# A change to a kernel

A Trainium2 kernel in raw Bass. Each change is traced through the code before it is run; then its result is given, and at the end why.

## The inputs

From the reference program:

~~~python
D_MODEL = 1024
BATCH = 1
SEQ = 128
DEPTH = 1
DEC_BATCH = 1
DEC_SEQ = 512
PAST_LEN = 128
GRID_W = 64
RMS_EPS = 1e-6
S5_WIDTH = D_MODEL // 2
S5_GROUP = 16
S5_GROUPS = S5_WIDTH // S5_GROUP
S5_STATE = 64
HG_HEADS = 4
HG_DK = 128
HG_DV = (D_MODEL // 2) // HG_HEADS
HG_WIDTH = HG_HEADS * HG_DV
HG_KW = HG_HEADS * HG_DK
HG_CHUNK = 64
N_EXPERTS = 16
N_GROUPS = 4
EXPERTS_PER_GROUP = N_EXPERTS // N_GROUPS
TOP_K = 2
D_FF = D_MODEL
MOE_BLOCK = 128
IN_COLS = S5_WIDTH + 3 * HG_KW + 2 * HG_WIDTH + 2 * D_MODEL
IN_SPLITS = (S5_WIDTH, S5_WIDTH + HG_KW, S5_WIDTH + 2 * HG_KW, S5_WIDTH + 3 * HG_KW,
             S5_WIDTH + 3 * HG_KW + HG_WIDTH, S5_WIDTH + 3 * HG_KW + 2 * HG_WIDTH,
             S5_WIDTH + 3 * HG_KW + 2 * HG_WIDTH + D_MODEL)
kernel_name = 'hybrid_s5_hgrn2_moe_diffusion_step'
~~~

The reference program's inputs, by name, type and shape:

~~~text
x_prompt: float32 [1, 128, 1024]
x_sample: float32 [1, 512, 1024]
state_s5_re: float32 [1, 1, 2, 32, 64]
state_s5_im: float32 [1, 1, 2, 32, 64]
state_hg: float32 [1, 1, 2, 4, 128, 128]
c: float32 [1, 1024]
c_ctx: float32 [1024]
w_ada: float32 [1, 1024, 6144]
b_ada: float32 [1, 6144]
norm1_w: float32 [1, 1024]
norm2_w: float32 [1, 1024]
w_in: float32 [1, 1024, 5120]
s5_lam_re: float32 [1, 2, 32, 64]
s5_lam_im: float32 [1, 2, 32, 64]
s5_log_step: float32 [1, 2, 32]
s5_b_re: float32 [1, 32, 64, 16]
s5_b_im: float32 [1, 32, 64, 16]
s5_c_re: float32 [1, 32, 16, 64]
s5_c_im: float32 [1, 32, 16, 64]
s5_d: float32 [1, 32, 16]
s5_w_glu: float32 [1, 512, 512]
s5_b_glu: float32 [1, 512]
hg_lb_logits: float32 [1, 2, 512]
hg_norm_w: float32 [1, 512]
w_br_s5: float32 [1, 512, 1024]
w_br_hg: float32 [1, 512, 1024]
w_out: float32 [1, 1024, 1024]
router_w: float32 [1024, 16]
router_b: float32 [16]
moe_w_gate: float32 [1, 16, 1024, 1024]
moe_w_up: float32 [1, 16, 1024, 1024]
moe_w_down: float32 [1, 16, 1024, 1024]
norm_f_w: float32 [1024]
~~~

## The kernel

This version passes the check below. Parts that the changes do not touch are left out, as marked.

~~~python
import numpy as np
import concourse.bass as bass
from concourse import mybir
from contextlib import ExitStack
F32 = mybir.dt.float32
I32 = mybir.dt.int32
U8 = mybir.dt.uint8
ALU = mybir.AluOpType
ACT = mybir.ActivationFunctionType
AX = mybir.AxisListType
P = 128
D = 1024
KD = D // P
SAMPLE = 512
# ... lines 15 to 17 left out
CH = TOK // P
SCH = SAMPLE // P
EPS = 1e-6
BLK = 8
NB = TOK // BLK
# ... lines 23 to 30 left out
HEADS = 4
LEVELS = 7
TINY = 2.0 ** -60
EXPERTS, EGROUPS, EPG = 16, 4, 4
MB = 64
OVER = (2 * TOK - EXPERTS) // MB
NBLK = EXPERTS + OVER
X_ROWS = (NBLK + 2) * MB
Y_ROWS = NBLK * MB
DFF = 1024
KF = DFF // P
# ... lines 42 to 46 left out
GRP = 4
K_STEP = 10
SMALL = {}
_at = 0
# ... lines 51 to 57 stand in the diff
CONST = {"ident": (0, 128), "ones": (128, 128), "before": (256, 128), "reset_f": (384, 640), "reset_b": (1024, 640),
         "lower": (1664, 16), "eps": (1680, 1), "select": (1682, 2)}
CONST_COLS = 1696
def hybrid_step(nc, x_t, x_rows, pos_rows, small, const, masks, stream, w_out, norm_f, hg_state, router_w,
                w_gate, w_up, w_down, y_rows, s5_new, hg_new):
    ctx = ExitStack()
    with ctx:
        def sem(name):
            return ctx.enter_context(nc.semaphore(name))
        base = nc.sbuf_base
        base = (base + 63) // 64 * 64
        def at(name, offset, shape, dt=F32):
            return nc.alloc_sbuf_tensor_at(name, shape, dt, offset=base + offset)
# ... lines 71 to 100 left out
        ring0 = top[0]
# ... lines 102 to 150 left out
        diag = at("row_diag", qs0 + 33280, [P, 2, 512])
        a2_row = at("scale2_row", pool0, [P, 2, D])
        b2_row = at("shift2_row", pool0 + 8192, [P, 2, D])
        wo = at("w_out_sb", pool0 + 30720, [P, KD, D])
        xp = at("x_and_pos", pool0 + 63488, [P, 2, 2, D])
        x2 = at("x2", small_end, [P, CH, D])
# ... lines 157 to 168 stand in the diff
        ada_rows2 = [at(f"ada_rows2_{i}", w0 + 2048 * i, [P, GRP * P]) for i in range(3)]
        ada_rows2 += [ada_rows, ada_rows2[0]]
        rt = at("router_tiles", gone, [P, 24, CH * EXPERTS])
        rcmp = at("router_compare", gone + 24 * 320, [P, 2, CH * EXPERTS * EPG])
        rint = at("router_ints", gone + 24 * 320 + 2560, [P, 80], I32)
        rms2 = at("row_rms", gone + 24 * 320 + 2560 + 320, [P, 8 * CH])
        rw = at("router_w_sb", gone + 24 * 320 + 2560 + 512, [P, KD, EXPERTS])
        assert gone + 24 * 320 + 2560 + 512 + 512 <= small_end
        w_slot = [at(f"expert_w{s}", end - (s + 1) * 4096, [P, KD, P]) for s in range(3 * KF)]
        x_blk = at("x_block", qs0, [P, D])
        x_blk_t = at("x_block_t", qs0 + 4096, [P, KD, MB])
        act_t = at("act_t", qs0 + 8192, [P, KF, MB])
        y_blk = at("y_block", qs0 + 12288, [P, 512])
        silu = at("silu_tmp", qs0 + 16384, [P, 2, MB])
# ... lines 183 to 185 left out
        ps = ctx.enter_context(nc.psum_tensor("ps", [P, 8, 512], F32))
        def pair(job):
            n = job % 3
            return ps[:, 2 * n:2 * n + 2, 0:HALF]
        def pair_flat(job):
            n = job % 3
            return ps[:, 2 * n:2 * n + 2, :]
        def bank(job):
            return ps[:, 6 + job % 2, :]
        u_dram = nc.dram_tensor("u_scratch", [4, P, BLK, NB], F32, kind="Internal").ap()
        g_dram = nc.dram_tensor("g_scratch", [GROUPS, GC, BLK, NB], F32, kind="Internal").ap()
        x_sorted = nc.dram_tensor("x_sorted", [X_ROWS, D], F32, kind="Internal").ap()
# ... lines 198 to 211 left out
        x_scattered = sem("x_scattered")
        gu_in = [sem(f"gu_in{s}") for s in range(KF)]
        dn_in = [sem(f"dn_in{s}") for s in range(KF)]
        route_ready = sem("route_ready")
# ... lines 216 to 225 left out
        zeroed = sem("zeroed")
# ... lines 227 to 237 left out
        x_blk_in = sem("x_blk_in")
        y_copied = sem("y_copied")
        y_free = sem("y_free")
        xt_done = sem("xt_done")
        y_stored = sem("y_stored")
# ... lines 243 to 248 stand in the diff
        step_ready = sem("step_ready")
        lb_sub = sem("lb_sub")
        lb_exp = sem("lb_exp")
# ... lines 252 to 262 left out
        for_dve = sem("for_dve")
        node_ready = sem("node_ready")
        dve_took = sem("dve_took")
# ... lines 266 to 293 left out
        for name, count in (("ada1a", 3), ("ss1", 1), ("ada1b", 1), ("u", 4), ("q", 4), ("gt", 8), ("x", 8), ("ff", 4), ("fb", 4), ("v", 5),
                            ("y", 4), ("ada2", 5), ("glu", 4), ("kt", 10), ("fill", 8), ("head", 9), ("gate", 12), ("h2t", 10)):
            A[name] = n
            n += count
# ... lines 298 to 304 stand in the diff
            a, m = SMALL[name]
            return sm[:, a:a + m]
        def con(name):
            a, m = CONST[name]
            return cst[:, a:a + m]
        def bc(ap, axis, m):
            shape = list(ap.shape)
            return ap.unsqueeze(axis).broadcast_to(tuple(shape[:axis] + [m] + shape[axis:]))
        ident, ones = con("ident"), con("ones")
        TOTAL, DEST = NBLK, NBLK + 1
        START = DEST + 2 * CH
        EXPERT = START + EXPERTS
        IN_MERGE = 12
# ... lines 318 to 322 left out
            return A["head"] + HEAD_JOBS.index(f"G{n}") if n < 4 else A["gate"] + n - 4
        def squares_job(c):
            return A["head"] + HEAD_JOBS.index(f"S{c}")
# ... lines 326 to 332 stand in the diff
            return A["fill"] + 2 * i
        def g_job(i):
            return A["fill"] + 2 * i + 1
        def node_job(s, c):
            return V["node"] + s * CH + c + min(4, (s + 1) // 3)
# ... lines 338 to 343 left out
        def _(sp):
            sp.dma_start(sm[:, :], small).then_inc(small_in, 16)
            sp.dma_start(x_tt[:, :, :], x_t).then_inc(x_in, 16)
            for s in range(RING):
                sp.dma_start(ring[:, s, :, :], stream[s, :, :, :]).then_inc(tile_in[s], 16)
                if s == 1:
                    sp.dma_start(cst[:, :], const).then_inc(const_in, 16)
            sp.dma_start(mask_f[:, :, :], masks).then_inc(masks_in, 16)
            with sp.Fori(1, TILES // RING) as i:
                for s in range(RING):
                    sp.wait_ge(tile_used, i * RING + (s - RING + 1))
                    sp.dma_start(ring[:, s, :, :], stream[bass.ds(i * RING + s, 1), :, :, :]
                                 .rearrange("a p k c -> p (a k) c")).then_inc(tile_in[s], 16)
            for t in range(TILES // RING * RING, TILES):
                sp.wait_ge(tile_used, t - RING + 1)
                sp.dma_start(ring[:, t % RING, :, :], stream[t, :, :, :]).then_inc(tile_in[t % RING], 16)
            sp.wait_ge(y_hg_ready, CH)
            sp.dma_start(wo[:, :, :], w_out).then_inc(wo_in, 16)
            sp.wait_ge(hg_out, 32)
            for c in range(2):
                sp.dma_start(xp[:, c, 0, :], x_rows[c, :, :]).then_inc(xp_in[c], 16)
                sp.dma_start(xp[:, c, 1, :], pos_rows[c, :, :]).then_inc(xp_in[c], 16)
            sp.wait_ge(tile_used, TILES)
            sp.dma_start(nf_row[:, :], norm_f[0:1, :].partition_broadcast(P)).then_inc(norm_f_in, 16)
            for c in range(2, CH):
                sp.wait_ge(x2_ready, c - 1)
                sp.dma_start(xp[:, c % 2, 0, :], x_rows[c, :, :]).then_inc(xp_in[c % 2], 16)
                if c < SCH:
                    sp.dma_start(xp[:, c % 2, 1, :], pos_rows[c, :, :]).then_inc(xp_in[c % 2], 16)
            sp.wait_ge(h2_ready, CH)
# ... lines 374 to 383 stand in the diff
                b = sp.value_load(rint[0:1, bass.ds(n + START, 1)], min_val=0, max_val=NBLK)
                e = sp.value_load(rint[0:1, bass.ds(n + EXPERT, 1)], min_val=0, max_val=EXPERTS - 1)
                for f in range(KF):
                    sp.wait_ge(gu_done, b * KF + (f + 1))
                    sp.dma_start(w_slot[3 * f][:, :, :], w_gate[bass.ds(e, 1), f, :, :, :]
                                 .rearrange("a p k c -> p (a k) c")).then_inc(gu_in[f], 16)
                    sp.dma_start(w_slot[3 * f + 1][:, :, :], w_up[bass.ds(e, 1), f, :, :, :]
                                 .rearrange("a p k c -> p (a k) c")).then_inc(gu_in[f], 16)
                for f in range(KF):
                    sp.wait_ge(down_done, b * KF + (f + 1))
                    sp.dma_start(w_slot[3 * f + 2][:, :, :], w_down[bass.ds(e, 1), f, :, :, :]
                                 .rearrange("a p k c -> p (a k) c")).then_inc(dn_in[f], 16)
            for c in range(CH):
                sp.wait_ge(fin_ready, c + 1)
                sp.dma_start(y_rows[c, :, :], fin[c][:, :]).then_inc(out_done, 16)
            sp.wait_ge(out_done, 16 * CH)
            sp.wait_ge(s5_out, 16)
        def dest(c, j):
            return rint[:, DEST + CH * j + c:DEST + 1 + CH * j + c]
# ... lines 403 to 408 left out
        ZEROED = 16 * ((X_ROWS + P - 1) // P + (OVER * MB + P - 1) // P - 2)
        @block.gpsimd
        def _(pool):
            steps = [0]
            def done(ins):
                steps[0] += 1
                ins.then_inc(pool_step, 1)
                pool.wait_ge(pool_step, steps[0])
# ... lines 417 to 427 left out
            for r in range(0, X_ROWS, P):
                n = min(P, X_ROWS - r)
                pool.dma_start(x_sorted[r:r + n, :].rearrange("r (h d) -> r h d", h=2), bc(zero[0:n, :], 1, 2))\
                    .then_inc(zeroed, 16)
            for r in range(EXPERTS * MB, Y_ROWS, P):
                n = min(P, Y_ROWS - r)
                pool.dma_start(y_sorted[r:r + n, :].rearrange("r (h d) -> r h d", h=2), bc(zero[0:n, :], 1, 2))\
                    .then_inc(zeroed if r < Y_ROWS - 2 * P else y_stored, 16)
            pool.wait_ge(zeroed, ZEROED)
# ... lines 437 to 457 left out
            pool.wait_ge(zeroed, ZEROED)
            pool.wait_ge(dest_ready, 1)
            pool.wait_ge(h2_ready, CH)
            for c in range(CH):
                for j in range(2):
                    pool.indirect_dma_start(out=x_sorted, out_offset=bass.IndirectOffsetOnAxis(ap=dest(c, j), axis=0),
                                            in_=h2[:, c, :], in_offset=None).then_inc(x_scattered, 16)
            pool.wait_ge(route_ready, 1)
            pool.sem_inc(y_copied, 1)
            blocks = pool.value_load(rint[0:1, TOTAL:TOTAL + 1], min_val=EXPERTS, max_val=NBLK)
            with pool.Fori(0, NBLK) as i:
                with pool.If(i < blocks):
# ... lines 470 to 472 left out
                    for half in range(2):
                        pool.dma_start(y_sorted[bass.ds(i * MB, MB), 512 * half:512 * half + 512],
                                       y_blk[MB * half:MB * half + MB, :]).then_inc(y_stored, 16)
                pool.nop()
            pool.wait_ge(y_stored, blocks * 32 + 32)
# ... lines 478 to 485 left out
        def _(act):
# ... lines 487 to 491 left out
            nc.scalar.activation(lt[:, 2, :], par("log_step"), ACT.Exp).then_inc(step_ready, 1)
            act.wait_ge(lb_sub, 1)
            nc.scalar.activation(lb[:, :], lb[:, :], ACT.Exp).then_inc(lb_exp, 1)
            def take(job, out, func, src=None, **kw):
                act.wait_ge(for_act, job + 1)
                nc.scalar.activation(out, pair(job) if src is None else src, func, **kw).then_inc(act_took, 1)
# ... lines 498 to 527 left out
            for n in range(8):
                d, ri, half = n // 4, n // 2 % 2, n % 2
# ... lines 530 to 532 left out
            for n in range(8):
                d, ri, half = n // 4, n // 2 % 2, n % 2
                job = A["x"] + n
                c0 = d * 32 + ri * PAIRS + 8 * half
                src = pair(job).rearrange("p a (i b) -> p a i b", b=NB)
# ... lines 538 to 580 left out
            for n in range(10):
                d, c = divmod(n, CH)
                if n == CH:
                    act.wait_ge(for_dve, V["kv"] + 4)
                job = A["kt"] + n
                take(job, kd_t[:, c, :, :].rearrange("p h d -> p (h d)"), ACT.Copy, pair_flat(job)[:, 0, :])
            for n in range(len(STEPS)):
                exp_in_place(3 + n)
                if n % 3 == 1 and n < 12:
                    i = n // 3
                    act.wait_ge(for_dve, (V["ada2"] if i == 0 else end_job(i - 1)) + 1)
# ... lines 592 to 599 left out
            def square_o(c):
                act.wait_ge(for_dve, V["o"] + c + 1)
                nc.scalar.activation(o_sq[:, c % 2, :, :], bank(V["o"] + c).rearrange("p (h t) -> p h t", h=HEADS),
                                     ACT.Square).then_inc(osq_ready, 1)
            def rstd_o(*chunks):
                for c in chunks:
                    if c >= 2:
                        act.wait_ge(dve_took, V["o"] + c - 1)
# ... lines 608 to 629 left out
            for n in range(4, 2 * KD):
                act.wait_ge(dve_took, br_job(n - 4, 1) + 1)
                take_gate(n)
            def square2(c):
                act.wait_ge(x2_ready, c + 1)
                nc.scalar.activation(h2[:, c, :], x2[:, c, :], ACT.Square, accum_out=rms2[:, c:c + 1])\
# ... lines 636 to 645 left out
            def take_logit(c):
                job = h2_job("L", c)
                take(job, rt[:, 0, EXPERTS * c:EXPERTS * c + EXPERTS], ACT.Copy, pair_flat(job)[:, 0, 0:EXPERTS])
# ... lines 649 to 658 left out
            take_h2(3)
            take_logit(2)
            take_h2(4)
            take_logit(3)
# ... lines 663 to 679 stand in the diff
                        act.wait_ge(gu_done, i * KF + f + 1)
                        nc.scalar.activation(silu[:, f % 2, :], ps[:, f % 2, 0:MB], ACT.Silu).then_inc(silu_ready, 1)
                    act.wait_ge(xt_done, i + 2)
# ... lines 683 to 689 stand in the diff
                    .then_inc(fss_sum, 1)
                act.wait_ge(fss_sum, c + 1)
                nc.scalar.activation(rms2[:, 24 + c:25 + c], rms2[:, 16 + c:17 + c], ACT.Sqrt, scale=1.0 / D, bias=eps)\
                    .then_inc(fss_ready, 1)
        @block.vector
        def _(dve):
# ... lines 696 to 702 left out
            def done(ins):
                note(ins)
                settle()
            def took(ins, job):
                ins.then_inc(dve_took, 1)
                dve.wait_ge(dve_took, job + 1)
            def pos_add():
                xs = x_tt[:, :, 0:SAMPLE].rearrange("p k (r c) -> p k r c", c=64)
                row = bc(par("pos_row").rearrange("p (k r) -> p k r", r=8), 3, 64)
                col = bc(par("pos_col").rearrange("p (k c) -> p k c", c=64), 2, 8)
                for k in range(4):
                    vec.tensor_tensor(xs[:, k, :, :], xs[:, k, :, :], row[:, k, :, :], ALU.add)
                    last = vec.tensor_tensor(xs[:, 4 + k, :, :], xs[:, 4 + k, :, :], col[:, k, :, :], ALU.add)
                last.then_inc(x_ready, 1)
            def norm2(c):
# ... lines 718 to 720 left out
                done(vec.scalar_tensor_tensor(h2[:, c, :], x2[:, c, :], rms2[:, 8 + c:9 + c], a2_row[:, cv, :],
                                                    ALU.mult, ALU.mult))
                vec.tensor_tensor(h2[:, c, :], h2[:, c, :], b2_row[:, cv, :], ALU.add).then_inc(h2_ready, 1)
# ... lines 724 to 732 left out
            vec.tensor_tensor(lb[:, :], par("lb_logits"), par("lb_logits"), ALU.subtract).then_inc(lb_sub, 1)
# ... lines 734 to 736 left out
            li = par("lam_im")
            done(vec.tensor_scalar(lr, par("lam_re"), -1e-4, None, ALU.min))
# ... lines 739 to 802 left out
            def vectors(job, j0, count):
                dve.wait_ge(for_dve, job + 1)
                bias = bc(par("b_ada")[:, j0:j0 + count], 2, 2)
                src = bank(job)[:, 0:2 * count].rearrange("p (j v) -> p j v", v=2)
# ... lines 807 to 840 left out
            def take_kernels():
                for n in range(4):
                    job = V["k"] + n
                    dve.wait_ge(for_dve, job + 1)
                    src = bank(job).rearrange("p (j d c) -> p j d c", j=2, d=2)
# ... lines 846 to 915 left out
            for m in range(4):
                dve.wait_ge(act_took, A["glu"] + m + 1)
                out = y_s5[:, m, :].rearrange("p (b t) -> p t b", t=BLK)
                src = g_t[:, m, :].rearrange("p (t b) -> p t b", t=BLK)
                gate = sig_glu[:, :, :].rearrange("p a n -> p (a n)").rearrange("p (t b) -> p t b", t=BLK)
                vec.tensor_tensor(out, src, gate, ALU.mult).then_inc(glu_used, 1)
# ... lines 922 to 936 left out
            for n in range(8):
# ... lines 938 to 940 left out
                dve.wait_ge(for_dve, job + 1)
                src = bank(job).rearrange("p (h v) -> p h v", h=HEADS)
                if c == SCH:
                    last = vec.tensor_copy(st[:, d, SCH, :, :], src)
                else:
                    to = c + 1 if d == 0 else c - 1
# ... lines 947 to 953 left out
            def take_diag():
                for c in range(CH):
                    job = V["diag"] + c
                    dve.wait_ge(for_dve, job + 1)
                    took(vec.tensor_tensor(att[:, c, :, :], bank(job).rearrange("p (h t) -> p h t", h=HEADS),
                                           bc(ident, 1, HEADS), ALU.mult), job)
            def take_nodes(s):
                d, l = STEPS[s]
                dve.wait_ge(mask_ready, 1)
                half = (P // 2) >> l
# ... lines 964 to 966 left out
                for c in range(CH):
                    job = node_job(s, c)
                    dve.wait_ge(for_dve, job + 1)
                    of = mask[:, d * LEVELS + l, :].rearrange("p (n w c) -> p n w c", w=2, c=half)[:, :, side, :]
                    vec.copy_predicated(queries(att[:, c, :, :].rearrange("p h t -> p (h t)")), bc(of, 1, HEADS),
                                        queries(bank(job))).then_inc(dve_took, 1)
# ... lines 973 to 976 left out
            for s, (d, l) in enumerate(STEPS):
                half = (P // 2) >> l
                f_all, k_all = (ff, kf) if d == 0 else (fb, kb)
                def nodes(t):
                    return t[:, :, :].rearrange("p h t -> p (h t)").rearrange("p (n w c) -> p n w c", w=2, c=half)
                b, e, x, kv, qv = nodes(f_all), nodes(ex), nodes(node_x[s % 2]), nodes(k_all), nodes(q)
                n = HEADS * TOK // (2 * half)
                left, right = b[:, :, 0, :], b[:, :, 1, :]
                mid = (left[:, :, half - 1:half] if d == 0 else right[:, :, 0:1]).broadcast_to((P, n, half))
# ... lines 986 to 1005 left out
            dve.wait_ge(dve_took, V["o"])
            note(vec.scalar_tensor_tensor(scale2[:, :, :], mod[:, 32:40, :], 1.0, bc(par("norm2"), 2, 2), ALU.add,
# ... lines 1008 to 1016 left out
            for c in range(CH):
                job = V["o"] + c
                dve.wait_ge(rstd_ready, c + 1)
                dve.wait_ge(for_dve, job + 1)
                took(vec.tensor_tensor(o_sb[:, :, :], bank(job).rearrange("p (h t) -> p h t", h=HEADS),
                                       orms[:, c % 2, :, :], ALU.mult), job)
                for h in range(HEADS):
                    last = vec.scalar_tensor_tensor(y_hg[:, h, c * P:(c + 1) * P], o_sb[:, h, :],
                                                    par("hg_norm")[:, h:h + 1], g_hg[:, h, c * P:(c + 1) * P],
                                                    ALU.mult, ALU.mult)
                last.then_inc(y_hg_ready, 1)
                dve.wait_ge(y_hg_ready, c + 1)
            ROWS = ((g1_row, mod[:, 16:24, :]), (a2_row, scale2[:, :, :]), (b2_row, mod[:, 24:32, :]),
# ... lines 1030 to 1037 stand in the diff
                dve.wait_ge(for_dve, job + 1)
                took(vec.tensor_copy(ROWS[n // 4][0][:, n // 2 % 2, 512 * (n % 2):512 * (n % 2) + 512], bank(job)), job)
            make_diag(0)
            for m in range(KD):
                for w in range(2):
                    dve.wait_ge(act_took, gate_job(2 * m + w) + 1)
                    for a in range(2):
                        job = br_job(2 * m + w, a)
                        dve.wait_ge(for_dve, job + 1)
                        out = mtmp[:, a, :] if w == 0 else merged[:, m, a * HALF:(a + 1) * HALF]
                        took(vec.tensor_tensor(out, bank(job)[:, 0:HALF], gates[:, m % 2, w, a, :], ALU.mult), job)
                    n = 2 * m + w
                    if n < IN_MERGE:
# ... lines 1051 to 1056 stand in the diff
            for c in range(CH):
                cv = 0 if c < SCH else 1
                dve.wait_ge(xp_in[c % 2], 32 * (c // 2) + (32 if c < SCH else 16))
# ... lines 1060 to 1070 stand in the diff
            N_SC, N_SEL, N_RANK, N_GS, N_GR, N_M, N_W, N_D5, N_POS, N_CAR, N_CNT, N_OV, N_INC, N_OB, N_START, \
                N_AFTER, N_ROW, N_T1, N_T2, N_A, N_B = range(21)
            cmp1 = rcmp[:, 0, :].rearrange("p (g j k) -> p g j k", j=EPG, k=EPG)
            cmp2 = rcmp[:, 1, :].rearrange("p (g j k) -> p g j k", j=EPG, k=EPG)
            lower = con("lower").rearrange("p (j k) -> p j k", j=EPG)
            def ranks(out, vals, groups):
# ... lines 1077 to 1080 left out
                done(vec.tensor_tensor(c2, other, own, ALU.is_equal))
                done(vec.tensor_tensor(c2, c2, bc(lower, 1, groups), ALU.mult))
# ... lines 1083 to 1085 left out
            done(vec.tensor_tensor(tile3(N_SEL), tile3(N_SC), bc(par("router_b"), 1, CH), ALU.add))
            sel = rt[:, N_SEL, :].rearrange("p (g j) -> p g j", j=EPG)
            ranks(rt[:, N_RANK, :].rearrange("p (g j) -> p g j", j=EPG), sel, CH * EGROUPS)
            done(vec.tensor_scalar(rt[:, N_RANK, :], rt[:, N_RANK, :], 1.5, None, ALU.is_lt))
            done(vec.tensor_tensor(rt[:, N_T1, :], rt[:, N_SEL, :], rt[:, N_RANK, :], ALU.mult))
            done(vec.tensor_reduce(rt[:, N_GS, 0:20], rt[:, N_T1, :].rearrange("p (g j) -> p g j", j=EPG), AX.X, ALU.add))
            ranks(rt[:, N_GR, 0:20].rearrange("p (g j) -> p g j", j=EGROUPS),
                  rt[:, N_GS, 0:20].rearrange("p (g j) -> p g j", j=EGROUPS), CH)
            done(vec.tensor_scalar(rt[:, N_GR, 0:20], rt[:, N_GR, 0:20], 0.5, None, ALU.is_lt))
            vec.tensor_tensor(rt[:, N_M, :].rearrange("p (g j) -> p g j", j=EPG),
                              rt[:, N_RANK, :].rearrange("p (g j) -> p g j", j=EPG), bc(rt[:, N_GR, 0:20], 2, EPG),
                              ALU.mult).then_inc(sel_ready, 1)
            dve.wait_ge(sel_ready, 1)
            done(vec.tensor_tensor(rt[:, N_W, :], rt[:, N_SC, :], rt[:, N_M, :], ALU.mult))
            done(vec.tensor_reduce(rt[:, N_D5, 0:5], tile3(N_W), AX.X, ALU.add))
            done(vec.reciprocal(rt[:, N_D5, 0:5], rt[:, N_D5, 0:5]))
            done(vec.tensor_tensor(tile3(N_W), tile3(N_W), bc(rt[:, N_D5, 0:5], 2, EXPERTS), ALU.mult))
            job = V["prefix"]
            dve.wait_ge(for_dve, job + 1)
            pre = bank(job)
            note(vec.tensor_copy(rt[:, N_T2, :], pre[:, 80:160]))
            took(vec.tensor_copy(rt[:, N_POS, :], pre[:, 0:80]), job)
            settle()
            for c in range(1, CH):
                if c == 1:
                    done(vec.tensor_copy(tile3(N_CAR)[:, 1, :], tile3(N_T2)[:, 0, :]))
                else:
                    done(vec.tensor_tensor(tile3(N_CAR)[:, c, :], tile3(N_CAR)[:, c - 1, :], tile3(N_T2)[:, c - 1, :],
# ... lines 1114 to 1119 stand in the diff
            done(vec.tensor_scalar(ov, cnt, 1.0 / MB, None, ALU.mult))
            done(vec.tensor_tensor(over, bc(ov, 2, more), bc(par("count")[:, 1:1 + more], 1, EXPERTS), ALU.is_gt))
            done(vec.tensor_reduce(ov, over, AX.X, ALU.add))
            place, key, turn = (rt[:, N_GR, 20 + 16 * j:36 + 16 * j] for j in range(3))
            ids = par("count")[:, 0:EXPERTS]
            sq1, sq2 = (rcmp[:, j, 0:EXPERTS * EXPERTS].rearrange("p (e o) -> p e o", e=EXPERTS) for j in range(2))
            done(vec.scalar_tensor_tensor(key, cnt, float(EXPERTS), ids, ALU.mult, ALU.add))
            done(vec.memset(key[:, 0:1], -1.0))
            done(vec.tensor_tensor(sq1, bc(key, 2, EXPERTS), bc(key, 1, EXPERTS), ALU.is_gt))
            done(vec.tensor_reduce(place, sq1, AX.X, ALU.add))
            note(vec.tensor_scalar(turn, place, -2.0, float(2 * EXPERTS), ALU.mult, ALU.add))
# ... lines 1131 to 1133 left out
            done(vec.tensor_tensor(sq1, bc(place, 2, EXPERTS), bc(place, 1, EXPERTS), ALU.is_gt))
            done(vec.tensor_tensor(sq1, sq1, bc(ov, 1, EXPERTS), ALU.mult))
# ... lines 1136 to 1138 left out
            done(vec.scalar_tensor_tensor(tile3(N_ROW), bc(start, 1, CH), float(MB), tile3(N_POS), ALU.mult, ALU.add))
            big = float(1 << 20)
            done(vec.tensor_scalar(rt[:, N_T1, :], rt[:, N_M, :], -big, big, ALU.mult, ALU.add))
            note(vec.tensor_tensor(rt[:, N_A, :], rt[:, N_ROW, :], rt[:, N_T1, :], ALU.add))
            done(vec.tensor_tensor(rt[:, N_B, :], rt[:, N_ROW, :], rt[:, N_M, :], ALU.mult))
            note(vec.tensor_reduce(rt[:, N_D5, 0:5], tile3(N_A), AX.X, ALU.min))
            done(vec.tensor_reduce(rt[:, N_D5, 5:10], tile3(N_B), AX.X, ALU.max))
            for j, n in enumerate((N_A, N_B)):
                done(vec.tensor_tensor(tile3(n), tile3(n), bc(rt[:, N_D5, 5 * j:5 * j + 5], 2, EXPERTS), ALU.is_equal))
                done(vec.tensor_tensor(rt[:, n, :], rt[:, n, :], rt[:, N_W, :], ALU.mult))
                done(vec.tensor_reduce(rt[:, N_GS, 20 + 5 * j:25 + 5 * j], tile3(n), AX.X, ALU.add))
            vec.tensor_copy(rint[:, DEST:DEST + 2 * CH], rt[:, N_D5, 0:10]).then_inc(dest_ready, 1)
            own = bc(par("count")[:, 0:NBLK], 2, EXPERTS)
            r1 = rcmp[:, :, :].rearrange("p a n -> p (a n)")[:, 0:NBLK * EXPERTS].rearrange("p (j e) -> p j e", j=NBLK)
            done(vec.tensor_tensor(r1, own, bc(after, 1, NBLK), ALU.is_ge))
            done(vec.tensor_reduce(rt[:, N_T1, 0:NBLK], r1, AX.X, ALU.add))
            note(vec.tensor_copy(rint[:, 0:NBLK], rt[:, N_T1, 0:NBLK]))
            done(vec.tensor_tensor(sq2, bc(ids, 2, EXPERTS), bc(place, 1, EXPERTS), ALU.is_equal))
            done(vec.tensor_tensor(sq1, sq2, bc(start, 1, EXPERTS), ALU.mult))
            note(vec.tensor_reduce(turn, sq1, AX.X, ALU.add))
            done(vec.tensor_tensor(sq2, sq2, bc(ids, 1, EXPERTS), ALU.mult))
            done(vec.tensor_reduce(key, sq2, AX.X, ALU.add))
            done(vec.tensor_reduce(ob[:, 0:1], after, AX.X, ALU.max))
            note(vec.tensor_copy(rint[:, TOTAL:TOTAL + 1], ob[:, 0:1]))
# ... lines 1163 to 1173 stand in the diff
            with dve.Fori(0, NBLK) as i:
                with dve.If(i < blocks):
                    for f in range(KF):
                        dve.wait_ge(silu_ready, i * KF + f + 1)
                        vec.tensor_tensor(act_t[:, f, :], silu[:, f % 2, :], ps[:, 2 + f % 2, 0:MB], ALU.mult)\
# ... lines 1179 to 1181 left out
                    vec.tensor_copy(y_blk[:, :], ps[:, 4, :]).then_inc(y_copied, 1)
                dve.nop()
            for c in range(CH):
                cv = 0 if c < SCH else 1
                dve.wait_ge(summed, c + 1)
                vec.tensor_tensor(fin[c][:, :].rearrange("p (a n) -> p a n", a=2), ps[:, 2 * (c % 2):2 * (c % 2) + 2, :],
# ... lines 1188 to 1194 left out
        def _(pe):
            mm = nc.tensor.matmul
# ... lines 1197 to 1199 left out
            def dve_bank(job):
                if job >= 2:
                    pe.wait_ge(dve_took, job - 1)
# ... lines 1203 to 1212 left out
            def project(job, t, used=1, by_row=False):
                act_bank(job)
                w = tile(t)
                for k in range(KD):
                    if by_row:
                        pe.wait_ge(h_ready, k + 1)
                    for a in range(2):
                        last = mm(pair(job)[:, a, :], w[:, k, :], h_t[:, k, a * HALF:(a + 1) * HALF],
# ... lines 1221 to 1260 left out
            def outputs(c):
# ... lines 1262 to 1270 left out
                last.then_inc(for_dve, 1)
# ... lines 1272 to 1292 left out
            last.then_inc(for_dve, 1)
# ... lines 1294 to 1297 left out
            for n in range(8):
                d, ri, half = n // 4, n // 2 % 2, n % 2
# ... lines 1300 to 1308 left out
            for n in range(8):
                d, ri, half = n // 4, n // 2 % 2, n % 2
# ... lines 1311 to 1322 left out
            for n in range(4):
# ... lines 1324 to 1339 left out
                last.then_inc(for_dve, 1)
# ... lines 1341 to 1392 left out
            select(V["ada2"], A["ada2"] + 4, ada_rows2[4], 4 * GRP, ADA_MID - 4 * GRP).then_inc(for_dve, 1)
# ... lines 1394 to 1406 left out
            for d in range(2):
# ... lines 1408 to 1418 left out
                for n, c in enumerate((0, 1, 2, SCH) if d == 0 else (3, 2, 1, SCH)):
# ... lines 1420 to 1424 left out
                    last.then_inc(for_dve, 1)
            pe.wait_ge(diag_ready, 1)
            for c in range(CH):
                job = V["diag"] + c
                dve_bank(job)
                for h in range(HEADS):
                    last = mm(bank(job)[:, h * P:(h + 1) * P], node_x[1][:, h, c * P:(c + 1) * P],
                              q[:, h, c * P:(c + 1) * P], start=True, stop=True)
                last.then_inc(for_dve, 1)
            for s in range(len(STEPS)):
                pe.wait_ge(node_ready, s + 1)
                x = node_x[s % 2]
                for c in range(CH):
                    job = node_job(s, c)
                    dve_bank(job)
                    for h in range(HEADS):
                        both = x[:, h, c * P:(c + 1) * P]
                        last = mm(bank(job)[:, h * P:(h + 1) * P], both, both, start=True, stop=True)
                        if c == 0 and h == 0:
                            first(last)
                    last.then_inc(for_dve, 1)
                i = s // 3
                if i < 4:
# ... lines 1448 to 1452 left out
                    if s % 3 == 1:
                        dve_bank(end_job(i))
                        select(end_job(i), raw3_job(i), ada_rows, 0, end_tiles(i)).then_inc(for_dve, 1)
# ... lines 1456 to 1473 left out
            head_squares(4)
            gate(3, (1,))
            def spread(n):
# ... lines 1477 to 1483 stand in the diff
                    if m >= 2:
                        gate(2 * m + w)
                    if m == 0 and w == 1:
                        pe.wait_ge(y_hg_ready, CH)
                    br = tile(T_MERGE + 3 * m + 1)
                    y = y_s5 if w == 0 else y_hg
                    for a in range(2):
                        job = br_job(2 * m + w, a)
                        dve_bank(job)
                        for k in range(4):
                            last = mm(bank(job)[:, 0:HALF], br[:, 4 * w + k, :], y[:, k, a * HALF:(a + 1) * HALF],
# ... lines 1495 to 1497 left out
                        last.then_inc(for_dve, 1)
                    free_tiles((3 if m == 1 else 2) * w)
                    if 2 * m + w < IN_MERGE:
                        spread(2 * m + w)
            pe.wait_ge(for_dve, br_job(15, 1) + 1)
            pe.nop().then_inc(tile_used, owed[0])
            def turn_h2(c):
# ... lines 1505 to 1507 left out
                for k in range(KD):
                    last = nc.tensor.transpose(pair_flat(job)[:, k // 4, (k % 4) * P:(k % 4 + 1) * P],
                                               h2[:, c, k * P:(k + 1) * P], ident)
                last.then_inc(for_act, 1)
            def logits(c):
# ... lines 1513 to 1515 left out
                for k in range(KD):
                    last = mm(pair_flat(job)[:, 0, 0:EXPERTS], h2_t[c][:, k, :], rw[:, k, :], start=(k == 0),
                              stop=(k == KD - 1))
                last.then_inc(for_act, 1)
            pe.wait_ge(rw_in, 16)
            pe.wait_ge(wo_in, 16)
# ... lines 1522 to 1534 stand in the diff
                    logits(0)
            turn_h2(2)
            logits(1)
# ... lines 1538 to 1540 left out
            logits(3)
            logits(4)
            pe.wait_ge(sel_ready, 1)
            job = V["prefix"]
# ... lines 1545 to 1562 stand in the diff
                    pe.wait_ge(xt_copied, i + 1)
                    def down(f):
                        pe.wait_ge(prod_ready, i * KF + f + 1)
                        pe.wait_ge(dn_in[f], e * 16 + 16)
                        if f == 0:
                            pe.wait_ge(y_copied, i + 1)
                        for half in range(2):
                            last = mm(ps[MB * half:MB * half + MB, 4, :], act_t[:, f, :],
                                      w_slot[3 * f + 2][:, 4 * half:4 * half + 4, :].rearrange("p k c -> p (k c)"),
                                      start=(f == 0), stop=(f == KF - 1))
                        last.then_inc(down_done, 1)
                    for f in range(KF):
                        pe.wait_ge(gu_in[f], e * 32 + 32)
                        if f >= 2:
                            pe.wait_ge(prod_ready, i * KF + f - 1)
                        for w in range(2):
                            for k in range(KD):
                                for g in range(2):
                                    cols = slice(64 * g, 64 * g + 64)
                                    last = mm(ps[cols, 2 * w + f % 2, 0:MB], w_slot[3 * f + w][:, k, cols],
                                              x_blk_t[:, k, :], start=(k == 0), stop=(k == KD - 1))
# ... lines 1584 to 1590 stand in the diff
                pe.nop()
            pe.wait_ge(w_diag_ready, 1)
            for c in range(CH):
                pe.wait_ge(got_in[c], 32)
                if c >= 2:
                    pe.wait_ge(sum_took, c - 1)
                for half in range(2):
                    for j in range(2):
                        last = mm(ps[:, 2 * (c % 2) + half, :], w_diag[:, CH * j + c, :],
                                  got[2 * c + j][:, 512 * half:512 * half + 512], start=(j == 0), stop=(j == 1))
# ... lines 1601 to 1604 left out
def _constants():
    cst = np.zeros((P, CONST_COLS), np.float32)
    cst[:, 0:128] = np.eye(P)
    cst[:, 128:256] = 1.0
    cst[:, 256:384] = np.triu(np.ones((P, P)), 1)
    t = np.arange(TOK)
    cst[:, 384:1024] = (t % P != 0)
    cst[:, 1024:1664] = (t % P != P - 1)
    cst[:, 1664:1680] = np.tril(np.ones((EPG, EPG)), -1).reshape(-1)
# ... lines 1614 to 1616 left out
    masks = np.zeros((P, 2 * LEVELS, P), np.float32)
    s, t = np.arange(P)[:, None], np.arange(P)[None, :]
    for l in range(LEVELS):
        half = (P // 2) >> l
        left = (s // (2 * half) == t // (2 * half)) & (s // half % 2 == 0) & (t // half % 2 == 1)
# ... lines 1622 to 1624 left out
def _positions():
    quarter = D // 4
    grid_w = 64
    omega = (np.float32(1.0) / (np.float32(10000.0) ** (np.arange(quarter, dtype=np.float32) / np.float32(quarter))))
    def embed(n):
        ang = np.arange(n, dtype=np.float32)[:, None] * omega[None, :].astype(np.float32)
        return np.concatenate([np.sin(ang), np.cos(ang)], axis=-1).astype(np.float32)
    row, col = embed(SAMPLE // grid_w), embed(grid_w)
    full = np.concatenate([np.repeat(row, grid_w, axis=0), np.tile(col, (SAMPLE // grid_w, 1))], axis=-1)
    return row, col, full
def kernel(**inputs):
    import concourse.bacc as bacc
    from concourse.bass_utils import run_bass_kernel_spmd
    a = {k: np.asarray(x) for k, x in inputs.items()}
    x_all = np.concatenate([a["x_sample"][0], a["x_prompt"][0]], axis=0)
    row, col, full = _positions()
# ... lines 1641 to 1645 left out
    small = np.zeros((P, SMALL_COLS), np.float32)
    def fill(name, x):
        at, n = SMALL[name]
        small[:, at:at + n] = x
    fill("lam_re", by_state(a["s5_lam_re"][0]))
    fill("lam_im", by_state(a["s5_lam_im"][0]))
    fill("log_step", by_state(np.broadcast_to(a["s5_log_step"][0][:, :, None], (2, GROUPS, STATE))))
    fill("b_re", by_pair(a["s5_b_re"][0]))
    fill("b_im", by_pair(a["s5_b_im"][0]))
    fill("c_re", by_pair(a["s5_c_re"][0].transpose(0, 2, 1)))
    fill("c_im", by_pair(a["s5_c_im"][0].transpose(0, 2, 1)))
    h0 = np.stack([by_state(a["state_s5_re"][0, 0]).reshape(P, 2, PAIRS),
                   by_state(a["state_s5_im"][0, 0]).reshape(P, 2, PAIRS)], axis=2)
    fill("h0", h0.reshape(P, SLOT))
    cvec = np.stack([a["c"][0], a["c_ctx"]], axis=1)
    fill("cvec", cvec.reshape(KD, P, 2).transpose(1, 0, 2).reshape(P, 16))
    fill("b_ada", a["b_ada"][0].reshape(48, P).T)
    fill("norm1", a["norm1_w"][0].reshape(KD, P).T)
    fill("norm2", a["norm2_w"][0].reshape(KD, P).T)
    fill("lb_logits", a["hg_lb_logits"][0].reshape(8, P).T)
    fill("hg_norm", a["hg_norm_w"][0].reshape(4, P).T)
    fill("b_glu", a["s5_b_glu"][0].reshape(4, P).T)
    sd = np.zeros((4, 32, 8), np.float32)
    sd[:, :GC, :] = a["s5_d"][0].reshape(4, 4, 2, GC).transpose(1, 3, 0, 2).reshape(4, GC, 8)
    fill("s5_d", sd.reshape(P, 8))
    fill("router_b", a["router_b"][None, :])
# ... lines 1672 to 1678 stand in the diff
    glu = glu.reshape(2, 2, P, 4, P).transpose(0, 2, 1, 3, 4).reshape(2, P, KD, P)
    br = np.concatenate([_tiles(a["w_br_s5"][0], KD), _tiles(a["w_br_hg"][0], KD)], axis=2)
    merge = np.stack([w_in[24:32], br, w_in[32:40]], axis=1).reshape(3 * KD, P, KD, P)
    fill_in = [x for i in range(4) for x in (ada[16 + ADA_MID + GRP * i:16 + ADA_MID + GRP * i + GRP], w_in[20 + i:21 + i])]
    stream = np.concatenate([ada[0:16], w_in[0:20], ada[16:16 + ADA_MID], glu] + fill_in + [merge], axis=0)
    def expert_cols(w):
        return np.ascontiguousarray(w.reshape(EXPERTS, KD, P, KF, P).transpose(0, 3, 2, 1, 4))
    ins = {
# ... lines 1687 to 1696 left out
        "router_w": a["router_w"].reshape(KD, P, EXPERTS).transpose(1, 0, 2),
        "w_gate": expert_cols(a["moe_w_gate"][0]),
        "w_up": expert_cols(a["moe_w_up"][0]),
        "w_down": a["moe_w_down"][0].reshape(EXPERTS, KF, P, KD, P),
# ... lines 1701 to 1704 left out
    for name, x in ins.items():
        x = np.ascontiguousarray(x)
# ... lines 1707 to 1712 left out
    y = np.asarray(r.results[0]["out_y_rows"]).reshape(TOK, D)
    s5 = np.asarray(r.results[0]["out_s5_new"]).reshape(2, STATE, 2, 2, PAIRS)
    s5 = s5.transpose(3, 2, 4, 0, 1).reshape(2, 2, GROUPS, STATE)
    hg = np.asarray(r.results[0]["out_hg_new"])
    return (y[SAMPLE:][None], y[:SAMPLE][None], s5[0][None, None], s5[1][None, None], hg[None, None])
~~~

## The check

Each version is built for the chip and then run in the instruction-level simulator with its race detector on. The run must end, and the outputs must be finite and agree with the reference within bounds. A version can fail by a data race, a semaphore race, a deadlock, NaN or inf, wrong values, a read of memory that it has not written, or a refusal by the build. The simulator fills memory that was never written with NaN and refuses most reads of bytes that still belong to an earlier tile.

## Change 1, to the kernel above

~~~diff
--- before.py
+++ after.py
@@ -51,7 +51,7 @@
 for _name, _n in (("lam_re", 32), ("lam_im", 32), ("log_step", 32), ("b_re", 256), ("b_im", 256), ("c_re", 256),
                   ("c_im", 256), ("h0", 64), ("cvec", 16), ("b_ada", 48), ("norm1", 8), ("norm2", 8),
                   ("lb_logits", 8), ("hg_norm", 4), ("b_glu", 4), ("s5_d", 8), ("router_b", 16),
-                  ("pos_row", 32), ("pos_col", 256), ("id16", 16), ("count", 48)):
+                  ("pos_row", 32), ("pos_col", 256), ("id16", 16), ("count", 64)):
     SMALL[_name] = (_at, _n)
     _at += _n
 SMALL_COLS = _at
@@ -157,12 +157,12 @@
         g2_row = at("gate2_row", ring0, [P, 2, D])
         nf_row = at("norm_f_row", ring0 + 8192, [P, D])
         g1_row = at("gate1_row", gone, [P, 2, D])
-        diag2 = at("row_diag2", ring0 + 12288, [P, 2, 512])
         h2 = at("h2", qs0 + 20480, [P, CH, D])
         h2_t = [at(f"h2_t{c}", ring0 + 12288 + 4096 * c if c < 3 else pool0 + 16384 + 4096 * (c - 3), [P, KD, P])
                 for c in range(CH)]
         zero = at("zero", w0, [P, 512])
         w_diag = at("weight_diag", ring0 + 16384, [P, 2 * CH, P])
+        pick = at("first_tokens", ring0 + 21504, [P, CH, MB])
         ada_rows = at("ada_rows", end, [P, GRP * P])
         assert base + end + 2048 <= nc.sbuf_usable_end
         ada_rows1 = [at(f"ada_rows1_{i}", pool0 + 2048 * i, [P, GRP * P]) for i in range(4)]
@@ -243,6 +243,7 @@
         blocks_done = sem("blocks_done")
         got_in = [sem(f"got_in{s}") for s in range(CH)]
         w_diag_ready = sem("w_diag_ready")
+        pick_ready = sem("pick_ready")
         summed = sem("summed")
         sum_took = sem("sum_took")
         c_ready = sem("c_ready")
@@ -298,7 +299,7 @@
         n = 0
         V = {}
         for name, count in (("ada1", 1), ("k", 4), ("ada2", 1), ("kv", 8), ("diag", 5), ("node", 14 * CH + 4), ("o", 5),
-                            ("br", 44), ("wo", 10), ("prefix", 1), ("row", 4)):
+                            ("br", 44), ("wo", 14), ("prefix", 1)):
             V[name] = n
             n += count
         def par(name):
@@ -326,7 +327,9 @@
         def br_job(q, a):
             return V["br"] + 2 * q + min(q, IN_MERGE) + a
         def row_job(n):
-            return br_job(n, 2) if n < IN_MERGE else V["row"] + n - IN_MERGE
+            return br_job(n, 2) if n < IN_MERGE else V["wo"] + (2, 3, 6, 7)[n - IN_MERGE]
+        def wo_job(n):
+            return V["wo"] + n + 2 * min(2, n // 2)
         STEPS = [(d, l) for d in range(2) for l in range(LEVELS)]
         RAW1 = (A["ada1a"], A["ada1a"] + 1, A["ada1a"] + 2, A["ada1b"])
         def raw3_job(i):
@@ -374,10 +377,11 @@
             for f in range(KF):
                 if f == 5:
                     sp.wait_ge(act_took, h2_job("L", CH - 1) + 1)
+                sp.dma_start(w_slot[3 * f][:, :, :], w_gate[0, f, :, :, :]).then_inc(gu_in[f], 16)
+                sp.dma_start(w_slot[3 * f + 1][:, :, :], w_up[0, f, :, :, :]).then_inc(gu_in[f], 16)
                 if f == KF - 1:
                     sp.wait_ge(x_scattered, 16 * 2 * CH)
-                sp.dma_start(w_slot[3 * f][:, :, :], w_gate[0, f, :, :, :]).then_inc(gu_in[f], 16)
-                sp.dma_start(w_slot[3 * f + 1][:, :, :], w_up[0, f, :, :, :]).then_inc(gu_in[f], 16)
+                    sp.dma_start(x_blk[0:MB, :], x_sorted[MB:2 * MB, :]).then_inc(x_blk_in, 16)
                 sp.dma_start(w_slot[3 * f + 2][:, :, :], w_down[0, f, :, :, :]).then_inc(dn_in[f], 16)
             sp.wait_ge(route_ready, 1)
             with sp.Fori(1, EXPERTS) as n:
@@ -663,17 +667,13 @@
             take_logit(4)
             act.wait_ge(act_took, h2_job("L", CH - 1) + 1)
             nc.scalar.activation(rt[:, 0, :], rt[:, 0, :], ACT.Sigmoid).then_inc(logit_in, 1)
-            act.wait_ge(route_ready, 1)
-            blocks = act.value_load(rint[0:1, TOTAL:TOTAL + 1], min_val=EXPERTS, max_val=NBLK)
             def copy_x():
                 nc.scalar.activation(x_blk_t[:, :, :].rearrange("p k t -> p (k t)"), ps[:, 6, :], ACT.Copy)\
                     .then_inc(xt_copied, 1)
-            act.wait_ge(x_scattered, 16 * 2 * CH)
-            act.wait_ge(zeroed, ZEROED)
-            act.dma_start(x_blk[0:MB, :], x_sorted[0:MB, :]).then_inc(x_blk_in, 16)
             act.wait_ge(xt_done, 1)
             copy_x()
-            act.dma_start(x_blk[0:MB, :], x_sorted[MB:2 * MB, :]).then_inc(x_blk_in, 16)
+            act.wait_ge(route_ready, 1)
+            blocks = act.value_load(rint[0:1, TOTAL:TOTAL + 1], min_val=EXPERTS, max_val=NBLK)
             with act.Fori(0, NBLK) as i:
                 with act.If(i < blocks):
                     for f in range(KF):
@@ -683,7 +683,7 @@
                     copy_x()
                     act.dma_start(x_blk[0:MB, :], x_sorted[bass.ds(i * MB + 2 * MB, MB), :]).then_inc(x_blk_in, 16)
                 act.nop()
-            act.wait_ge(x_blk_in, blocks * 16 + 32)
+            act.wait_ge(x_blk_in, blocks * 16 + 16)
             for c in range(CH):
                 act.wait_ge(x3_ready, c + 1)
                 nc.scalar.activation(fsq[:, :], fin[c][:, :], ACT.Square, accum_out=rms2[:, 16 + c:17 + c])\
@@ -1030,8 +1030,7 @@
                     (g2_row, mod[:, 40:48, :]))
             def make_diag(n):
                 src = ROWS[n // 4][1][:, 4 * (n % 2):4 * (n % 2) + 4, n // 2 % 2]
-                to = diag if n < IN_MERGE else diag2
-                vec.tensor_tensor(to[:, n % 2, :].rearrange("p (k t) -> p k t", k=4), bc(ident, 1, 4), bc(src, 2, P),
+                vec.tensor_tensor(diag[:, n % 2, :].rearrange("p (k t) -> p k t", k=4), bc(ident, 1, 4), bc(src, 2, P),
                                   ALU.mult).then_inc(row_diag, 1)
             def take_row(n):
                 job = row_job(n)
@@ -1051,6 +1050,9 @@
                         take_row(n)
                         if n + 1 < IN_MERGE:
                             make_diag(n + 1)
+                    if n == 14:
+                        make_diag(IN_MERGE)
+                        make_diag(IN_MERGE + 1)
                 vec.tensor_tensor(merged[:, m, :], merged[:, m, :], mtmp[:, :, :].rearrange("p a t -> p (a t)"),
                                   ALU.add).then_inc(merged_ready, 1)
                 dve.wait_ge(merged_ready, m + 1)
@@ -1060,11 +1062,16 @@
                 if c < SCH:
                     done(vec.tensor_tensor(xp[:, c % 2, 0, :], xp[:, c % 2, 0, :], xp[:, c % 2, 1, :], ALU.add))
                 for half in range(2):
-                    job = V["wo"] + 2 * c + half
+                    job = wo_job(2 * c + half)
                     cols = slice(512 * half, 512 * half + 512)
                     dve.wait_ge(for_dve, job + 1)
                     took(vec.tensor_tensor(x2[:, c, cols], bank(job), g1_row[:, cv, cols], ALU.mult), job)
                 vec.tensor_tensor(x2[:, c, :], x2[:, c, :], xp[:, c % 2, 0, :], ALU.add).then_inc(x2_ready, 1)
+                if c < 2:
+                    for n in range(IN_MERGE + 2 * c, IN_MERGE + 2 * c + 2):
+                        take_row(n)
+                        if n + 2 < 16:
+                            make_diag(n + 2)
                 norm2(c)
             def tile3(n, m=EXPERTS):
                 return rt[:, n, 0:CH * m].rearrange("p (c e) -> p c e", c=CH)
@@ -1114,6 +1121,10 @@
                                            ALU.add))
             note(vec.tensor_tensor(rt[:, N_CNT, 0:16], tile3(N_CAR)[:, CH - 1, :], tile3(N_T2)[:, CH - 1, :], ALU.add))
             done(vec.tensor_tensor(tile3(N_POS)[:, 1:, :], tile3(N_POS)[:, 1:, :], tile3(N_CAR)[:, 1:, :], ALU.add))
+            done(vec.tensor_scalar(rt[:, N_D5, 10:15], tile3(N_M)[:, :, 0], -float(MB), float(MB), ALU.mult, ALU.add))
+            done(vec.tensor_tensor(rt[:, N_D5, 10:15], rt[:, N_D5, 10:15], tile3(N_POS)[:, :, 0], ALU.add))
+            vec.tensor_tensor(pick[:, :, :], bc(par("count")[:, 0:MB], 1, CH), bc(rt[:, N_D5, 10:15], 2, MB),
+                              ALU.is_equal).then_inc(pick_ready, 1)
             cnt, ov, inc, ob, start, after = (rt[:, n, 0:16] for n in (N_CNT, N_OV, N_INC, N_OB, N_START, N_AFTER))
             more = TOK // MB - 1
             over = rcmp[:, 0, 0:EXPERTS * more].rearrange("p (e j) -> p e j", e=EXPERTS)
@@ -1163,11 +1174,6 @@
             note(vec.tensor_copy(rint[:, EXPERT:EXPERT + EXPERTS], key))
             done(vec.tensor_scalar(rint[:, START:START + EXPERTS], turn, -1.0, None, ALU.add))
             vec.nop().then_inc(route_ready, 1)
-            make_diag(IN_MERGE)
-            for n in range(IN_MERGE, 16):
-                if n + 1 < 16:
-                    make_diag(n + 1)
-                take_row(n)
             vec.tensor_tensor(w_diag[:, :, :], bc(ident, 1, 2 * CH), bc(rt[:, N_GS, 20:30], 2, P), ALU.mult)\
                 .then_inc(w_diag_ready, 1)
             blocks = dve.value_load(rint[0:1, TOTAL:TOTAL + 1], min_val=EXPERTS, max_val=NBLK)
@@ -1477,7 +1483,7 @@
                 job = row_job(n)
                 pe.wait_ge(row_diag, n + 1)
                 dve_bank(job)
-                mm(bank(job), ones, (diag if n < IN_MERGE else diag2)[:, n % 2, :], start=True, stop=True).then_inc(for_dve, 1)
+                mm(bank(job), ones, diag[:, n % 2, :], start=True, stop=True).then_inc(for_dve, 1)
             pe.wait_ge(y_s5_ready, 1)
             for m in range(KD):
                 for w in range(2):
@@ -1522,13 +1528,16 @@
             pe.wait_ge(merged_ready, KD)
             for c in range(CH):
                 for half in range(2):
-                    job = V["wo"] + 2 * c + half
+                    job = wo_job(2 * c + half)
                     dve_bank(job)
                     for k in range(KD):
                         last = mm(bank(job), merged[:, k, c * P:(c + 1) * P], wo[:, k, 512 * half:512 * half + 512],
                                   start=(k == 0), stop=(k == KD - 1))
                     last.then_inc(for_dve, 1)
-                if c == 2:
+                if c < 2:
+                    spread(IN_MERGE + 2 * c)
+                    spread(IN_MERGE + 2 * c + 1)
+                elif c == 2:
                     turn_h2(0)
                 elif c == 3:
                     turn_h2(1)
@@ -1545,18 +1554,20 @@
             dve_bank(job)
             mm(bank(job)[:, 0:80], con("before"), rt[:, 5, :], start=True, stop=True)
             mm(bank(job)[:, 80:160], ones, rt[:, 5, :], start=True, stop=True).then_inc(for_dve, 1)
-            for n in range(IN_MERGE, 16):
-                spread(n)
+            pe.wait_ge(pick_ready, 1)
+            pe.wait_ge(dve_took, V["prefix"])
+            for k in range(KD):
+                for c in range(CH):
+                    last = mm(ps[:, 6, k * MB:(k + 1) * MB], h2[:, c, k * P:(k + 1) * P], pick[:, c, :],
+                              start=(c == 0), stop=(c == CH - 1))
+            last.then_inc(xt_done, 1)
             pe.wait_ge(route_ready, 1)
-            pe.wait_ge(dve_took, row_job(15) + 1)
             blocks = pe.value_load(rint[0:1, TOTAL:TOTAL + 1], min_val=EXPERTS, max_val=NBLK)
             def transpose_x():
                 for k in range(KD):
                     last = nc.tensor.transpose(ps[:, 6, k * MB:(k + 1) * MB], x_blk[0:MB, k * P:(k + 1) * P],
                                                ident[0:MB, 0:MB])
                 last.then_inc(xt_done, 1)
-            pe.wait_ge(x_blk_in, 16)
-            transpose_x()
             with pe.Fori(0, NBLK) as i:
                 with pe.If(i < blocks):
                     e = pe.value_load(rint[0:1, bass.ds(i, 1)], min_val=0, max_val=EXPERTS - 1)
@@ -1584,7 +1595,7 @@
                         last.then_inc(gu_done, 1)
                     for f in range(KF):
                         if f == KF // 2:
-                            pe.wait_ge(x_blk_in, i * 16 + 32)
+                            pe.wait_ge(x_blk_in, i * 16 + 16)
                         down(f)
                         if f == KF // 2:
                             transpose_x()
@@ -1672,7 +1683,7 @@
     fill("pos_row", row.T.reshape(4, P, 8).transpose(1, 0, 2).reshape(P, 32))
     fill("pos_col", col.T.reshape(4, P, 64).transpose(1, 0, 2).reshape(P, 256))
     fill("id16", np.tile(np.concatenate([np.eye(GC), np.zeros((GC, GC))]), (4, 1)))
-    fill("count", np.arange(48)[None, :])
+    fill("count", np.arange(64)[None, :])
     ada = _tiles(a["w_ada"][0], 48)
     w_in = _tiles(a["w_in"][0], 40)
     glu = _tiles(a["s5_w_glu"][0], 4)
~~~

### Trace

1. The diff in order:
   - `count` grows from 48 to 64 columns.
   - `diag2` goes. `pick` [P,5,64] is placed at `ring0 + 21504`, and the semaphore `pick_ready` is added.
   - The job table becomes `wo` 14 and loses `row`; `row_job` and `wo_job` are renumbered.
   - SP moves its `x_scattered` wait below the last gate and up loads, and loads block 1 of `x_sorted` into `x_blk`.
   - ACT drops its two first `x_blk` loads and moves the `route_ready` wait. Its final count becomes `blocks * 16 + 16`.
   - DVE makes rows 12 to 15 in the merge tail and the first two output chunks, and builds `pick`.
   - PE spreads those rows early, makes block 0's transposed input from `h2` and `pick` in bank 6, and waits for `x_blk_in` at `i * 16 + 16`.
   - The host fills `count` with 0..63.

2. Job numbers.
   - `wo_job(n) = n + 2*min(2, n//2)` gives 0,1,4,5,8,9,10,11,12,13 for n = 0..9. The rows take 2,3,6,7, so all fourteen are used once.
   - PE order: c=0 issues 0,1, then spreads 2,3. c=1 issues 4,5, then 6,7. c=2 starts at 8.
   - DVE takes 0,1, rows 2,3, then 4,5,6,7, the same order. `dve_took` therefore rises in step with `dve_bank`, which waits for `job - 1`.
   - The sum before `prefix` is 1+4+1+8+5+74+5+44+14 = 156, so `prefix` is job 156, in bank 6.

3. Can the row path deadlock or overwrite `diag`?
   - `make_diag(12)` and `(13)` come at n = 14, raising `row_diag` to 14. Slots 0 and 1 were last read by spreads 10 and 11, whose results `take_row(10)` and `take_row(11)` had waited for.
   - In c=0, `take_row(12)` waits for the matmul that read slot 0, then `make_diag(14)` fills slot 0. Rows 13 and 15 do the same in slot 1.
   - PE's spreads at c=1 need `row_diag` 15 and 16, which DVE raises in c=0 without needing anything later from PE. No cycle arises.

4. `diag` occupies qs0+33280..37376. `h2` starts at qs0+20480, so chunk 3 is 32768..36864 and chunk 4 follows; both overlap `diag`.
   - `square2(3)` writes chunk 3 after `x2_ready` reaches 4. That increment stands on DVE after `take_row(15)`, which waited for the last matmul reading `diag`.
   - The longer life of `diag` is closed by that order.

5. `g2_row` at ring0..ring0+8192 is now written in c=0 and c=1 instead of after routing.
   - The ring's stream tiles were read by merge matmuls that precede the output matmuls. DVE waits on `for_dve` for the latter.
   - The Trainium skill's tensor page says matmuls complete in program order, so those reads are over.
   - `nf_row` begins at ring0+8192 and does not touch it.

6. `pick` is 5*64*4 = 1280 bytes, at 21504..22784. `w_diag` is 10*128*4 = 5120 from 16384, ending exactly at 21504. `h2_t[2]` is 20480..24576 and overlaps `pick`. Its readers, `logits(2)`, precede `take_logit(2)`, the sigmoid's `logit_in`, `sel_ready` and `prefix`, all before DVE writes `pick`.

7. The value of `pick`.
   - `N_M` is 1 for a selected expert. The scalar step gives 0 when expert 0 is selected and 64 otherwise, and adding `N_POS` gives its exclusive position.
   - Comparing with 0..63 picks positions 0, 31 or 63 when selected. A value of 64 or more matches nothing, so empty columns are zero, as the zeroed `x_sorted` rows were.
   - `done` closes each dependent step. `N_D5` columns 10..14 are not rewritten by the printed lines, which later use 0..9.
   - Is block 0 expert 0 at start 0? `key[:, 0:1]` becomes -1, so its `place` is 0; SP preloads `w_gate[0]`. The start calculation is partly left out, but the preload already binds block 0 to that expert.

8. Bank 6. PE waits `dve_took >= 156`, which alone does not include prefix job 156.
   - PE also waits for `pick_ready`, raised after DVE's `took(..., job)` waited for 157 and `settle()`. The bank is free.
   - Each k sums five chunks with `start` at c=0. Clearing bits bank-wide leaves finished columns' data, and the groups never interleave.
   - The product is 128 feature rows by 64 tokens, the layout `copy_x` expects. ACT reads after `xt_done` 1, and the first `transpose_x` follows `xt_copied` 1.

9. `x_blk_in` and `x_blk`.
   - SP's load makes 16. At i=0 PE waits for 16, transposes, raises `xt_done` to 2, and ACT issues block 2's load, making 32. At i=1 PE waits for 32.
   - With `blocks = B` the total is 16*B+16, ACT's new final wait. Each increment is ordered before the next load by `xt_done`, though two queues issue them.
   - ACT's removed `zeroed` wait is covered: Pool waits for `ZEROED` before scattering, and SP waits for all 160 of `x_scattered`. The last row loaded is (34+2)*64+63, inside 37*64 rows.

10. Weight slots and `h2`. `w_slot[21]` and `w_slot[22]` now load before `x_scattered`, and `w_slot[23]` still after it.
    - PE's new matmuls read `h2` too, and SP's wait says nothing of `xt_done`. If one of these slots covered `h2`, the load would be unordered with either the scatter or PE.
    - Slots lie at end-98304..end-86016, and `h2` at qs0+20480..40960. The relation of `end` to `qs0` is in lines left out, so no overlap is shown.
    - The old wait's place hints at one but does not prove it; it may serve DMA traffic.

11. `x_blk_t` is written earlier than before, at qs0+4096..6144. By step 8 its write follows `xt_done`, long after the output matmuls. The `count` growth is 64 bytes per partition; no total can be formed.

12. Every printed counter, bank and live range closes. The riskiest new access is PE's read of `h2` beside the late expert-weight loads. For bank 6 the closing line is `pe.wait_ge(pick_ready, 1)`; for the slot addresses the deciding lines are left out. The forecast is a pass, with a data race on `h2` as the main doubt.

Verdict before the run: it passes the check (chance of passing: 63 in 100).

### Result

The version failed with a data race.

~~~text
RaceCondition: Single-core race (core 0)
WRITE(expert_w23_163) without proper synchronization with prior op READ(h2_118) which is PE instruction #2520, but this WRITE is only synchronized with PE instructions through #2495. The current op is SDMA packets on HWDGE queue of SP (qSPDynamicHW) engines 0,1,2,3,4,5,6,7,8,9,10,11,12,13,14,15 (#137 on engine 0).
Prior Instruction I-5809 :  PE Matmult out=[dt.float32@ps_set+3328:[[4096, 128], [1, 64]]] in=[dt.float32@first_tokens_126_set+256:[[320, 128], [1, 64]], dt.float32@h2_118_set+4608:[[5120, 128], [1, 128]]] start_tensor_calc=False stop_tensor_calc=True tile_size=(128, 128) tile_position=(0, 0) 
Current Instruction I-311 :  SP DMACopy out=[dt.float32@expert_w23_163_set:[[1024, 128], [1, 1024]]] in=[dt.float32@in_w_down_set+917504:[[1024, 128], [1, 1024]]] queue=qSPDynamicHW mode=Copy oob_is_err=True cce_op=AluOpType.bypass single_packet=False ant_dge_precooked=True  update:S[dn_in7]+=16
~~~

## Trying a fix

Step 10 found it: the message's slot 23 write (I-311) covers part of `h2`. PE #2520 (I-5809) is a `pick` matmul's `h2` read; SP is ordered only through #2495. The new reader set it off. SP needs `xt_done` 1 before this load alone.

~~~diff
--- before.py
+++ after.py
@@ -383,4 +383,5 @@
                     sp.wait_ge(x_scattered, 16 * 2 * CH)
                     sp.dma_start(x_blk[0:MB, :], x_sorted[MB:2 * MB, :]).then_inc(x_blk_in, 16)
+                    sp.wait_ge(xt_done, 1)
                 sp.dma_start(w_slot[3 * f + 2][:, :, :], w_down[0, f, :, :, :]).then_inc(dn_in[f], 16)
             sp.wait_ge(route_ready, 1)
~~~

The first `xt_done` increment stands on the last `pick` matmul, so all forty reads of `h2` end before slot 23 is written. Those matmuls need nothing that SP issues later, so no cycle arises; later `xt_done` increments follow on PE. The block 1 load stays ahead of the wait. What remains is a hidden fault in the expert loop, whose counts agree with steps 9 and 11; a pass is likely. Chance of passing: 88 in 100.

The patched version passed the check.

The run confirms that the wait removes the race; it was not run on a chip. It cures the fault: the last matmul of the `pick` loop raises `xt_done`. Only the overlap of slot 23's load with that loop is given up. The pass fits "this load alone", a guess at left-out addresses. That the expert loop's "counts agree with steps 9 and 11" is half true: step 11 counts nothing in that loop.

## Why change 1 failed

A load may reuse bytes only after all their readers. In the kernel before the change the last of them was the scatter, so the `x_scattered` wait protected slot 23's bytes. The `pick` loop runs after `pick_ready` and neither orders the scatter nor is ordered by it. The Trainium skill's tensor page says matmuls complete in program order, so the loop's last increment covers all its reads.

On a chip the same order is missing, and the Trainium skill's architecture page calls unsynchronized concurrent access a real hazard. The matmuls would likely finish before the scatter, but only by timing (not run).

The trace in hindsight. Step 10 reached the exact place: "SP's wait says nothing of xt_done". It then let the suspicion go with "it may serve DMA traffic" because the addresses of `end` and `qs0` are not printed.

The old code pointed to the answer. There SP read no `x_sorted`, so the plainest use of `sp.wait_ge(x_scattered, 16 * 2 * CH)` ahead of slots 21 to 23 was to protect what the scatter reads, `h2` and the `dest` columns of `rint`. The change moved two slots above that wait and kept `w_slot[23]` below it, which points to that slot. The `h2` transposes were already covered by `act_took` at `f == 5`. The patched version leaves the two moved loads where the change put them, and its pass agrees with that reading.

Step 12's "Every printed counter, bank and live range closes" contradicts step 10's open question.

To carry over. When a change adds a reader of a buffer, find each wait that guards the reuse of its bytes and check that it covers the new reader. A wait whose only plain use is to protect the previous last reader points to an overlap even where the addresses are not shown.
